# A change to a kernel

A Trainium2 kernel in raw Bass. Each change is traced through the code before it is run; then its result is given, and at the end why.

## The inputs

From the reference program:

~~~python
D_MODEL = 1024
BATCH = 1
SEQ = 512
DEPTH = 2
DEC_BATCH = 8
DEC_SEQ = 4
PAST_LEN = 4096
PAGE_SIZE = 128
N_MIXERS = 2
N_LRU = (DEPTH + 1) // 2
N_GDN = DEPTH // 2
CONV_W = 4
LRU_WIDTH = D_MODEL
LRU_BLOCKS = 4
LRU_BW = LRU_WIDTH // LRU_BLOCKS
LRU_C = 8.0
GDN_HEADS = 8
GDN_DK = 128
GDN_DV = 128
GDN_QK = GDN_HEADS * GDN_DK
GDN_VW = GDN_HEADS * GDN_DV
GDN_CONV_DIM = 2 * GDN_QK + GDN_VW
GDN_IN_DIM = GDN_CONV_DIM + GDN_VW + 2 * GDN_HEADS
GDN_CHUNK = 64
MEM_LEN = 256
XA_HEADS = 4
XA_HD = D_MODEL // XA_HEADS
D_FF = 3 * D_MODEL
N_EXPERTS = 8
TOP_K = 2
D_FF_EXPERT = D_FF // 2
DN_ALPHA = (2 * DEPTH) ** 0.25
DN_BETA = (8 * DEPTH) ** -0.25
LN_EPS = 1e-5
RMS_EPS = 1e-6
kernel_name = "hybrid_rglru_gdn_memxattn_decode_step"
~~~

The reference program's inputs, by name, type and shape:

~~~text
x_prompt: float32 [1, 512, 1024]
x_sample: float32 [8, 4, 1024]
mem_prompt: float32 [1, 256, 1024]
state_lru_h: float32 [1, 8, 1024]
state_lru_conv: float32 [1, 8, 3, 1024]
state_gdn_s: float32 [1, 8, 8, 128, 128]
state_gdn_conv: float32 [1, 8, 3, 3072]
cache_mem_k: float32 [2, 8, 256, 4, 256]
cache_mem_v: float32 [2, 8, 256, 4, 256]
ln_g: float32 [2, 3, 1024]
ln_b: float32 [2, 3, 1024]
xa_wq: float32 [2, 1024, 1024]
xa_wk: float32 [2, 1024, 1024]
xa_wv: float32 [2, 1024, 1024]
xa_wo: float32 [2, 1024, 1024]
lru_w_in: float32 [1, 1024, 2048]
lru_conv_w: float32 [1, 4, 1024]
lru_conv_b: float32 [1, 1024]
lru_gate_w: float32 [1, 4, 256, 512]
lru_gate_b: float32 [1, 4, 512]
lru_lambda: float32 [1, 1024]
lru_w_out: float32 [1, 1024, 1024]
gdn_w_in: float32 [1, 1024, 4112]
gdn_conv_w: float32 [1, 4, 3072]
gdn_a_log: float32 [1, 8]
gdn_dt_bias: float32 [1, 8]
gdn_norm_g: float32 [1, 128]
gdn_w_out: float32 [1, 1024, 1024]
ffn_w_gu: float32 [1, 1024, 6144]
ffn_w_down: float32 [1, 3072, 1024]
moe_router: float32 [1, 1024, 8]
moe_w_gu: float32 [1, 8, 1024, 3072]
moe_w_down: float32 [1, 8, 1536, 1024]
~~~

## The kernel

This version passes the check below. Parts that the changes do not touch are left out, as marked.

~~~python
import concourse.bass as bass
from concourse import mybir
from contextlib import ExitStack
P = 128
D, KT = 1024, 8
TP, NB, TS = 512, 8, 4
NS = NB * TS
T = TP + NS
HT = T // 2
CW, HIST = 4, 3
EXTP = HIST + TP
SEG = HIST + TS
# ... lines 13 to 16 left out
GH, C, NC = 8, 128, 4
NT = NC + 1
NE, FF, FT = 8, 1536, 12
# ... lines 20 to 23 left out
CAPS = (208, 192, 168, 160, 144, 136, 128, 128)
# ... lines 25 to 28 left out
WIDE = 4
SPLITS = 4
TBANK = (5, 6, 7, 0, 1, 2, 3, 5, 6, 7)
EARLY = 3
BLK = 4
ALPHA = float((2 * NL) ** 0.25)
LRU_C = 8.0
RAW, PIECES, PACE = 4, 4, 2
# ... lines 37 to 75 left out
def repeat(eng, n, body, chain=None, inner=None):
# ... lines 77 to 82 left out
    start, before = chain.base + chain.k, chain.total
    chain.base, chain.k = start, 0
    body(0)
    length = chain.total - before
# ... lines 87 to 92 left out
    chain.base, chain.k, chain.total = start + n * length, 0, before + n * length
def ge(eng, sem, val):
    if isinstance(val, int) and val <= 0:
        return
    eng.wait_ge(sem, val)
def trunk(nc, I, O):
    F, R = mybir.dt.float32, mybir.dt.float32r
    ALU, ACT, AX = mybir.AluOpType, mybir.ActivationFunctionType, mybir.AxisListType
    MUL, ADD, SUB = ALU.mult, ALU.add, ALU.subtract
    ds = bass.ds
    with ExitStack() as ctx:
        def sb(name, shape, dt=F):
            return ctx.enter_context(nc.sbuf_tensor(name, shape, dt))
        def sem(name):
            return ctx.enter_context(nc.semaphore(name))
        x = sb("x", [P, KT, T])
        at_x = nc.sbuf_base
        base_x = at_x - 4 * KT * T
        flat = lambda v: v.rearrange("p a b -> p (a b)")
        xh = sb("xh", [P, KT, T], R)
        xl = sb("xl", [P, KT, T], R)
# ... lines 114 to 119 stand in the diff
        hh = sb("hh", [P, FT, T], R)
        hl = sb("hl", [P, FT, T], R)
        WORK = 15200
        work = sb("work", [P, WORK])
        base_work = nc.sbuf_base - 4 * WORK
        lnsq = sb("lnsq", [P, 2, T])
        lnr = sb("lnr", [P, T])
        ps = ctx.enter_context(nc.psum_tensor("ps", [P, 8, 512], F))
        moe_x = nc.alloc_sbuf_tensor_at("moe_x", [P, 2 * KT * T], F, offset=at_x)
        moe_h = nc.alloc_sbuf_tensor_at("moe_h", [P, 2 * FT * T], F, offset=at_h)
        moe_wh = nc.alloc_sbuf_tensor_at("moe_wh", [P, SPLITS, KT, P], R, offset=at_x)
        moe_wl = nc.alloc_sbuf_tensor_at("moe_wl", [P, SPLITS, KT, P], R, offset=at_x + 4 * SPLITS * KT * P)
        rows_x = nc.dram_tensor("rows_x", (ROWS, D), F, kind="Internal").ap()
        rows_y = nc.dram_tensor("rows_y", (ROWS, D), F, kind="Internal").ap()
        def carve(arena=work, room=WORK):
            at = [0]
            def take(*shape):
                n = 1
                for s in shape:
                    n *= s
# ... lines 140 to 159 left out
        w_in = [sem(f"w_in{j}") for j in range(RAW)]
        w_split = sem("w_split")
        w_used = sem("w_used")
# ... lines 163 to 198 left out
        m_wh, WH = lru_gate_full, 4 * BLK
        m_wl, WL = lru_gate_ev, 4 * BLK
# ... lines 201 to 222 left out
        d_kk, d_arg, d_dt, d_bl, d_pt, d_pte, d_ut, d_ute, d_wt, d_wte = (
            sem("d_kk"), sem("d_arg"), sem("d_dt"), sem("d_bl"), sem("d_pt"), sem("d_pte"),
            sem("d_ut"), sem("d_ute"), sem("d_wt"), sem("d_wte"))
        d_vn, d_vne, d_o, d_s, d_oe = sem("d_vn"), sem("d_vne"), sem("d_o"), sem("d_s"), sem("d_oe")
        d_svt, d_svte, d_svn, d_svne, d_so, d_sds, d_ssn, d_kdm = (
            sem("d_svt"), sem("d_svte"), sem("d_svn"), sem("d_svne"), sem("d_so"), sem("d_sds"), sem("d_ssn"),
            sem("d_kdm"))
        d_osq, d_oss, d_olog, d_ostd, d_on, d_yh, d_yl, d_sout = (
            sem("d_osq"), sem("d_oss"), sem("d_olog"), sem("d_ostd"), sem("d_on"), sem("d_yh"), sem("d_yl"), sem("d_sout"))
# ... lines 232 to 244 left out
        S_O = [S_Q[0] + 8, None]
# ... lines 246 to 253 left out
        S_MOE = S_O[1] + 8
        W_MOE = W_Q1 + 16
        assert S_MOE == W_MOE and W_MOE + NE * 36 == SLOTS
# ... lines 257 to 286 left out
        own = bass.AP(A_own.tensor, A_own.offset, [A_own.ap[0], [NB * NS, KT], [NS + TS, NB], [1, TS]])
        crossed = ps[:, 3, 0:2 * P].rearrange("p (a h t) -> p h a t", a=2, h=XH)
        high, low = (v[:, :, TP:T].rearrange("p (h a) t -> p h a t", a=2) for v in (xh, xl))
        tk = carve()
        F_s, F_h, F_g = tk(2, T), tk(2, T), tk(T)
        R_l, R_m = tk(NT, 8), tk(NT, 8)
        R_i = tk(NT, 8).bitcast(mybir.dt.uint32)
        R_f, R_w, R_g, R_o, R_row = tk(NT, 8), tk(NT, 2), tk(NT, NE), tk(NT, NE), tk(T)
        R_over = tk(1).bitcast(mybir.dt.int32)
        R_sel, R_cum, R_sl, R_tmp = tk(NT + 1, 8), tk(NT + 1, 8), tk(NT, 8), tk(NT, 8)
        R_limit, R_base, R_key, R_km, R_kf, R_start, R_ov = tk(8), tk(8), tk(8), tk(8), tk(8), tk(8), tk(8)
        R_ki = tk(8).bitcast(mybir.dt.uint32)
        R_perm, R_pb = tk(NE, 8), tk(NE, 8)
        R_mix, R_gp = tk(NT, NE * 8), tk(NT, NE)
        R_at = tk(2, NT)
        R_slot = tk(2, NT).bitcast(mybir.dt.uint32)
        M_tri = tk(P)
        C_st, C_mv, C_rs, C_nb = tk(NT, 12), tk(NT, 2), tk(NT, 1), tk(NT, 1)
        M_half, M_sum, M_hf = tk(2, CMAX), tk(2, CMAX), tk(2, CMAX)
        tk(-(M_hf.offset - work[:, :].offset) % 8)
        M_x1 = tk(2 * KT * CMAX)
        M_hs = tk(2 * FT * CMAX)
        moe_x0 = nc.alloc_sbuf_tensor_at("moe_x0", [P, 2 * KT * CMAX], R, offset=base_x)
# ... lines 310 to 315 stand in the diff
        Z_turned = lnr
        Z_at, Z_w, Z_wl = R_g.rearrange("p a b -> p (a b)")[:, 0:2 * NT].rearrange("p (m t) -> p m t", m=2), R_f.rearrange("p a b -> p (a b)")[:, 0:2 * NT].rearrange("p (m t) -> p m t", m=2), R_o.rearrange("p a b -> p (a b)")[:, 0:2 * NT].rearrange("p (m t) -> p m t", m=2)
        Z_slot = R_i.rearrange("p a b -> p (a b)")[:, 0:2 * NT].rearrange("p (m t) -> p m t", m=2)
        def rows_of(r):
            c = CAPS[r]
            if r < WIDE:
                return (moe_x0, moe_x1)[r % 2][:, 0:2 * KT * c].rearrange("p (k a c) -> p k a c", a=2, c=c)
            return (flat(x), M_x1)[r % 2][:, 0:KT * c].rearrange("p (k c) -> p k c", c=c)
        def hidden_of(r):
            c = CAPS[r]
            if r < WIDE:
                return moe_hs[:, 0:2 * FT * c].rearrange("p (f a c) -> p f a c", a=2, c=c)
            return M_hs[:, 0:FT * c].rearrange("p (f c) -> p f c", c=c)
        tk = carve(moe_h, 2 * FT * T)
        T_x, M_in, M_y = tk(NT, D), [tk(2, D), tk(2, D)], tk(2, D)
        M_s, M_yt = tk(2, CMAX), tk(2, CMAX)
        tk = carve(moe_x, 2 * KT * T)
        Y_in = [(tk(D), tk(D)) for _ in range(NC)] + [(M_in[0][:, 0, :], M_in[0][:, 1, :])]
        tk = carve()
        G_eg, G_vb, G_dt, G_at = tk(2, T), [tk(NT, P) for _ in range(2)], [tk(NC, P) for _ in range(2)], [tk(NC, P) for _ in range(2)]
        G_u, G_bl, G_pt = [tk(NC, P) for _ in range(2)], tk(NC, P), tk(NC, P)
# ... lines 337 to 356 left out
        own_s = [bass.AP(v.tensor, v.offset, [v.ap[0], [NS + TS, NB], [1, TS]]) for v in spread]
# ... lines 358 to 364 left out
        def _(sp):
            def load(t, shift):
                for j in range(RAW):
                    ge(sp, w_used, t * RAW + (j + 1 - RAW))
                    sp.dma_start(raw[:, j:j + 1, :, :], I["weights"][ds(t * RAW + (j + shift), 1)].rearrange(
                        "o p (k c) -> p o k c", k=KT)).then_inc(w_in[j], 16)
            def turns(slot, n, dram):
                t0 = slot // RAW
                load(t0, dram - slot)
                if n > RAW:
                    with sp.Fori(t0 + 1, t0 + n // RAW) as t:
                        load(t, dram - slot)
            def cache(l):
                for i in range(RING, PAIRS):
                    sp.wait_ge(c_used, PAIRS * l + i - RING + 1)
                    sp.dma_start(A_ring[i % RING], I["cache"][l, 2 * i:2 * i + 2].rearrange("i p c -> p i c")).then_inc(
                        c_in[i % RING], 16)
            load(0, W_KV0)
            sp.wait_ge(w_in[0], 16)
            sp.dma_start(x[:, :, :], I["xT"]).then_inc(ld_x, 16)
# ... lines 385 to 397 left out
                if l == 0:
                    turns(S_KV1[1], 4, W_KV1 + 4)
                    turns(S_FFN, HALVES * 36, W_FFN)
                    turns(S_KV1[2], 4, W_KV1 + 8)
                    turns(S_GDN, 4 * GH + 8, W_GDN)
                    turns(S_KV1[3], 4, W_KV1 + 12)
            sp.wait_ge(r_dve, ORDER)
            held = [sp.value_load(R_ki[0:1, r:r + 1], min_val=0, max_val=NE - 1) for r in range(NE)]
            def expert_slot(n):
                r, q = divmod(n, 36)
                j = (S_MOE + n) % RAW
                sp.dma_start(raw[:, j:j + 1, :, :], I["weights"][ds(held[r] * 36 + (W_MOE + q), 1)].rearrange(
                    "o p (k c) -> p o k c", k=KT)).then_inc(w_in[j], 16)
            for n in range(RAW):
                sp.wait_ge(w_used, S_MOE + n + 1 - RAW)
                expert_slot(n)
            sp.wait_ge(r_dve, COUNTED)
            over = sp.value_load(R_over[0:1, 0:1], min_val=0, max_val=1)
            with sp.If(over > 0):
                for n in range(RAW, NE * 36):
                    sp.wait_ge(w_used, S_MOE + n + 1 - RAW)
# ... lines 419 to 429 stand in the diff
        def _(pool):
            nc.gpsimd.memset(flat(lnsq)[:, 0:D], 0.0).then_inc(zeroed, 1)
            pool.wait_ge(ld_tab, 16)
            one_col = tc("ones", 0, 1).to_broadcast((P, KT * P // PIECES))
            def split(t, direct, offset, ahead=False):
                for j in range(RAW):
                    pool.wait_ge(w_in[j], t * 16 + 16)
                    if not ahead:
                        ge(pool, w_used, t * RAW + (j + 1 - PACE - (direct if j < PACE else 0)))
                    h1, l1, r1 = wh[:, j], wl[:, j], raw[:, j]
                    for q in range(PIECES):
                        k0, k1 = q * KT // PIECES, (q + 1) * KT // PIECES
                        nc.gpsimd.tensor_tensor(flat(h1[:, k0:k1]), flat(r1[:, k0:k1]), one_col, MUL).then_inc(pool_hi, 1)
                    for q in range(PIECES):
                        k0, k1 = q * KT // PIECES, (q + 1) * KT // PIECES
                        pool.wait_ge(pool_hi, PIECES * t * RAW + (PIECES * (j - offset) + q + 1))
                        low = nc.gpsimd.tensor_tensor(flat(l1[:, k0:k1]), flat(r1[:, k0:k1]), flat(h1[:, k0:k1]).bitcast(F), SUB)
                    low.then_inc(w_split, 1)
            def turns(slot, n, direct, offset, ahead=False):
                t0 = slot // RAW
                split(t0, direct, offset, ahead)
                if n > RAW:
                    with pool.Fori(t0 + 1, t0 + n // RAW) as t:
                        split(t, 0, offset)
# ... lines 454 to 460 left out
            turns(S_Q[1], S_MOE - S_Q[1], 4, 32, ahead=True)
            pool.wait_ge(r_dve, COUNTED)
            over = pool.value_load(R_over[0:1, 0:1], min_val=0, max_val=1)
            with pool.If(over > 0):
                turns(S_MOE, NE * 36, 0, 32)
            with pool.Else():
# ... lines 467 to 483 left out
                def hidden_parts(r, f):
                    c, n = CAPS[r], r * FT + f
                    own = hidden_of(r)
                    pool.wait_ge(m_hf, HF + n + 1)
                    nc.gpsimd.tensor_copy(own[:, f, 0, :], M_hf[:, f % 2, 0:c]).then_inc(m_hp, 1)
                    pool.wait_ge(m_hp, HP0 + 2 * n + 1)
                    nc.gpsimd.tensor_tensor(own[:, f, 1, :], M_hf[:, f % 2, 0:c], own[:, f, 0, :].bitcast(F), SUB).then_inc(m_hp, 1)
# ... lines 491 to 494 left out
                for r in range(NE):
                    c, b = CAPS[r], BASE[r]
                    if r + 1 < WIDE:
# ... lines 498 to 507 left out
                    if r + 1 < WIDE:
# ... lines 509 to 520 left out
        def _(pe):
            mm = nc.tensor.matmul
            def lin_steps(slot, direct, par_, i, ah, al, fresh=None, per=6, signals=(ln_xh, ln_xl)):
                pe.wait_ge(w_split, slot + (1 - direct))
                c = 0
                for n, (w, a) in enumerate(((wh, ah), (wl, ah), (wh, al))):
                    for k in range(KT):
                        if fresh is not None and n != 1:
                            pe.wait_ge(signals[n // 2], fresh + k + 1)
                        for h in range(2):
# ... lines 531 to 533 left out
                            if c == 6 * KT:
                                last.then_inc(w_used, 1)
                            if c % per == 0:
                                yield
            def opening(slot, direct, ah, al, tiles, signals):
                parts = ((wh, ah), (wl, ah), (wh, al))
                for s in range(2):
                    pe.wait_ge(w_split, slot + s + (1 - direct))
# ... lines 542 to 551 left out
                for s in range(2):
# ... lines 553 to 559 left out
                    last.then_inc(w_used, 1)
# ... lines 561 to 563 left out
            def linear(slot, direct, ah, al, freed, base, fresh=None, opened=False):
                if fresh is not None:
                    pairs = [lin_steps(slot + s, direct, s, s, ah, al, fresh=fresh, per=2 * KT) for s in range(2)]
# ... lines 567 to 572 left out
                for s in range(2 if opened or fresh is not None else 0, 8):
                    if s >= 2:
                        pe.wait_ge(freed, base + s - 1)
                    lin_tile(slot + s, direct, s % RAW, s % 2, ah, al)
# ... lines 577 to 606 left out
            def kv(l, lo, hi):
                if lo == 12 * l:
                    pe.wait_ge(mem_in, 16 if l == 0 else 64)
                for t in range(lo, hi):
                    if l == 0 and 8 <= t < 12 and t % 4 < 2:
                        pe.wait_ge(lru_gelu, 2 + t % 4 + 1)
                    elif l == 0 and t >= 12 and t % 4 < 2:
                        pe.wait_ge(lru_gelu, 6 + t % 4 + 1)
                    elif t >= 2:
                        pe.wait_ge(kv_ev, 16 * l + t - 1)
                    slot = kv_at(l, t)
                    pe.wait_ge(w_in[slot % RAW], 16 * (slot // RAW + 1))
                    b, q = 2 * (t % 2), slot % RAW
                    if t < 8:
                        for k in range(KT):
                            last = mm(ps[:, b, 0:MEM], raw[:, q, k, :], A_mem[:, k, :], start=(k == 0), stop=(k == KT - 1))
                    else:
                        for mt in range(MT):
                            for k in range(KT):
                                last = mm(ps[:, b, mt * P:(mt + 1) * P], A_mem[:, k, mt * P:(mt + 1) * P], raw[:, q, k, :],
                                          start=(k == 0), stop=(k == KT - 1))
                    last.then_inc(w_used, 1)
            def attention(l):
# ... lines 630 to 660 left out
                for h in range(XH):
# ... lines 662 to 665 left out
                    elif h == 1:
                        scores(3)
                    elif h == 3:
# ... lines 669 to 679 left out
                    elif h == 2:
# ... lines 681 to 683 left out
                    elif h == 3:
# ... lines 685 to 704 left out
            def experts(n, slot, direct, e0, first_ln):
                def one(e):
                    e36, e12, e8 = e * 36 + slot, (e + e0) * FT, (e + e0) * KT
# ... lines 708 to 733 left out
                    def down(g):
                        for q in range(4 * FT):
                            d, f = divmod(q, FT)
                            s, k = divmod(q, KT)
# ... lines 738 to 748 left out
                            if k == KT - 1:
                                last.then_inc(w_used, 1)
# ... lines 751 to 878 left out
            def sample_state(h):
                pe.wait_ge(d_kdm, h + 1)
# ... lines 881 to 886 left out
            def head(h):
# ... lines 888 to 892 left out
                pe.wait_ge(d_bl, h + 1)
# ... lines 894 to 940 left out
                for c in range(NC):
# ... lines 942 to 949 left out
                    elif c == 1:
                        sample_v(h)
                    elif c == 2:
# ... lines 953 to 986 left out
            opening(S_GOUT, 28, hh, hl, range(GH - 1), (d_yh, d_yl))
# ... lines 988 to 991 left out
            def turn_tokens(lo, hi):
                for i in range(lo, hi):
                    hf, tt = divmod(i, NT)
# ... lines 995 to 1041 left out
            def turn(r, d):
# ... lines 1043 to 1046 left out
                elif d == 0 and r + 1 < NE:
                    if r + 1 < WIDE:
# ... lines 1049 to 1056 left out
                pe.wait_ge(r_dve, SHARED + 1)
                pe.wait_ge(m_xe, KT // 2 * NE)
                for tt in range(NT):
                    n = P if tt < NC else NS
                    last = nc.tensor.transpose(ps[:, 6 + tt // NC, (tt % NC) * P:(tt % NC) * P + n], Z_share[0:n, tt, :], ident[0:n, 0:n])
                last.then_inc(r_pe, 1)
            def last_products(tt):
                n = P if tt < NC else NS
                for hf in range(2):
                    if tt >= 2:
                        pe.wait_ge(c_stat, tt - 1)
                    last = mm(ps[0:n, 4 + 2 * (tt % 2) + hf, :], Z_turned[:, tt * P:tt * P + n], M_y[:, 0, 512 * hf:512 * hf + 512],
                              start=True, stop=True)
                last.then_inc(r_pe, 1)
            def expert(r):
                c, e12, e36 = CAPS[r], r * FT, S_MOE + r * 36
                own, hid = rows_of(r), hidden_of(r)
                pe.wait_ge(m_xe, KT // 2 * (r + 1))
                for q in range(24):
                    slot, g, j = e36 + q, q // 4, q % 4
                    if j % 2 == 0:
# ... lines 1078 to 1086 stand in the diff
                        turn(r - 1, KT - 2)
                    if q == 3 and r:
                        turn(r - 1, KT - 1)
                    if q == 5 and r == NE - 1:
                        turn_shares()
                if r + 1 < NE:
                    expert_rows(r + 1)
                pe.wait_ge(m_h, (r - WIDE + 1) * FT)
                for q in range(KT * FT):
# ... lines 1096 to 1105 stand in the diff
                    if f == FT // 2 and d:
                        turn(r, d - 1)
            def in_parts(bank, rel, k, moving, first, last_one):
                c = moving.shape[-1]
                mm(ps[:, bank, 0:2 * c], moe_wh[:, rel % SPLITS, k, :], moving.rearrange("p a c -> p (a c)"),
                   start=first, stop=False)
                return mm(ps[:, bank, 0:c], moe_wl[:, rel % SPLITS, k, :], moving[:, 0, :], start=False, stop=last_one)
            def wide_expert(r):
                own, hid, base = rows_of(r), hidden_of(r), r * 36
                pe.wait_ge(m_xl, XL + KT // 2 * (r + 1))
                for q in range(24):
                    f, j = q // 2, q % 2
                    if j == 0:
                        if r or f >= 2:
                            pe.wait_ge(m_sum, SUM + r * FT + f - 1)
                    if r and q < 4:
                        pe.wait_ge(m_yt, KT * r - 3 + q)
                    pe.wait_ge(m_wl, WL + base + q + 1)
                    for k in range(KT):
                        last = in_parts(2 * (f % 2) + j, base + q, k, own[:, k], k == 0, k == KT - 1)
                    last.then_inc(w_used, 1)
# ... lines 1127 to 1130 left out
                for q in range(KT * FT):
                    d, f = divmod(q, FT)
                    rel, k = base + 24 + q // KT, q % KT
                    if k == 0:
                        pe.wait_ge(m_wl, WL + rel + 1)
                    if q == 0:
                        pe.wait_ge(m_sum, SUM + r * FT + FT - 1)
                    elif f == 0 and d == 2:
                        pe.wait_ge(m_sum, SUM + r * FT + FT)
                    elif f == 0 and d >= 4:
# ... lines 1141 to 1143 left out
                    last = in_parts(d % 4, rel, k, hid[:, f], f == 0, f == FT - 1)
                    if k == KT - 1:
                        last.then_inc(w_used, 1)
# ... lines 1147 to 1150 left out
            with pe.If(over > 0):
# ... lines 1152 to 1156 left out
                experts(NE, S_MOE, 32, HALVES, 5)
                pe.wait_ge(f_y, KT * (HALVES + NE))
                last_norm(5)
            with pe.Else():
                first_rows()
                for r in range(NE):
                    (wide_expert if r < WIDE else expert)(r)
# ... lines 1164 to 1183 left out
        def _(act):
            A = nc.scalar.activation
            s = Serial(act, act_chain)
            act.dma_start(A_mem, I["memT"].rearrange("p (a b) -> p a b", b=MEM)).then_inc(mem_in, 16)
            act.wait_ge(mem_in, 16)
            act.dma_start(tab[:, :], I["tables"]).then_inc(ld_tab, 16)
            act.dma_start(par[:, :], I["params"]).then_inc(ld_par, 16)
            lgw = I["lru_gate"]
            def gate_weights(b):
                act.dma_start(L_gw, lgw[b].rearrange("p (a b) -> p a b", a=KT)).then_inc(lru_gw_in, 16)
            def kv(l, t):
                act.wait_ge(w_used, kv_at(l, t) + 1)
                if l == 1 and t < 4:
                    s(A(A_st[:, t, :], ps[:, 2 * (t % 2), 0:MEM], ACT.Copy), kv_ev, 16 * l + t + 1)
                elif t < 8:
                    s(A(A_k[:, t, :], ps[:, 2 * (t % 2), 0:MEM], ACT.Copy), kv_ev, 16 * l + t + 1)
                else:
                    s(A(A_v[:, :, (t - 8) * P:(t - 7) * P], ps[:, 2 * (t % 2), 0:MEM].rearrange("p (a b) -> p a b", b=P),
                        ACT.Copy), kv_ev, 16 * l + t + 1)
# ... lines 1203 to 1206 left out
            for k in range(KT):
                s(A(xh[:, k, :], x[:, k, :], ACT.Copy), x_split_h, k + 1)
# ... lines 1209 to 1273 left out
            def piece(l, i):
                act.dma_start(A_ring[i], I["cache"][l, 2 * i:2 * i + 2].rearrange("i p c -> p i c")).then_inc(c_in[i], 16)
            def attention(l):
                for t in range(8):
                    act.wait_ge(w_used, S_Q[l] + t + 1)
                    s(A(two(A_q[:, t, :]), pair(t % 2), ACT.Copy, scale=XD ** -0.5), q_ev, 8 * l + t + 1)
# ... lines 1280 to 1286 left out
                for h in range(XH):
# ... lines 1288 to 1291 left out
                    s(A(A_pt, ps[:, 6:8, :], ACT.Copy), pa_pt, n + 1)
# ... lines 1293 to 1297 left out
                    if h == 3:
                        act.wait_ge(c_used, PAIRS * (l + 1))
                        s(A(A_so, ps[:, 2, 0:XD], ACT.Copy), ss_act, 4 * l + S_OUT)
                        act.wait_ge(ss_pe, 2 * l + S_OUTT)
                        s(A(high, crossed, ACT.Copy), ss_act, 4 * l + S_HIGH)
                    act.wait_ge(pa_o, n + 1)
                    s(A(xh[:, 2 * h:2 * h + 2, 0:TP], ps[:, 0:2, :], ACT.Copy), pa_oh, n + 1)
                    if h == 1:
                        act.wait_ge(ss_pe, 2 * l + S_PROBT)
                        s(A(own, ps[:, 3, 0:MT * P].rearrange("p (g b c) -> p g b c", g=KT, b=NB), ACT.Copy), ss_act, 4 * l + S_SPREAD)
            def experts(n, slot, e0, gated):
                def one(e):
                    e36, e12 = e * 36 + slot, (e + e0) * FT
                    def up(g):
                        for j in range(2):
                            act.wait_ge(w_used, e36 + g * 4 + (2 * j + 1))
# ... lines 1314 to 1316 left out
                            s(A(hh[:, ds(g * 2 + j, 1), :], F_h[:, j:j + 1, :], ACT.Copy), f_hh, e12 + g * 2 + (j + 1))
# ... lines 1318 to 1322 left out
            def ext(b):
                for j in range(2):
                    act.wait_ge(w_used, S_LRU[b] + j + 1)
                    ge(act, lru_cst, 2 * b + j - 1)
                    s(A(L_ext[:, j, HIST:HIST + HT], ps[:, 2 * j, 0:HT], ACT.Copy))
                    s(A(L_ext[:, j, HIST + HT:HIST + TP], ps[:, 2 * j + 1, 0:TP - HT], ACT.Copy))
                    s(A(L_ext[:, j, EXTP:EXT].rearrange("p (a b) -> p a b", b=SEG)[:, :, HIST:SEG],
                        ps[:, 2 * j + 1, TP - HT:HT].rearrange("p (a b) -> p a b", b=TS), ACT.Copy),
                      lru_ext, 2 * b + j + 1)
            def gelu(b):
                for j in range(2):
                    act.wait_ge(w_used, S_LRU[b] + 2 + j + 1)
# ... lines 1335 to 1353 left out
            def high_part(b, j):
                act.wait_ge(lru_dve, 6 * b + j + 5)
                s(A(hh[:, 2 * b + j, :], L_b[:, j, :], ACT.Copy), lru_yh, 2 * b + j + 1)
# ... lines 1357 to 1388 left out
            act.wait_ge(w_used, S_LOUT + 8)
# ... lines 1390 to 1407 left out
            def ext(h, j):
                act.wait_ge(w_used, S_GDN + 4 * h + j + 1)
                ge(act, d_conv, 3 * (h - 1) + j + 1)
                s(A(G_ext[:, j, HIST:HIST + HT], ps[:, 0, 0:HT], ACT.Copy))
                s(A(G_ext[:, j, HIST + HT:HIST + TP], ps[:, 1, 0:TP - HT], ACT.Copy))
                s(A(G_ext[:, j, EXTP:EXT].rearrange("p (a b) -> p a b", b=SEG)[:, :, HIST:SEG],
                    ps[:, 1, TP - HT:HT].rearrange("p (a b) -> p a b", b=TS), ACT.Copy), d_ext, 3 * h + j + 1)
            def conv_state(h):
                ge(act, d_cso, 16 * h)
                s(A(G_cst[:, :, 0:HIST], G_ext[:, :, TP:EXTP], ACT.Copy))
                for j in range(3):
                    s(A(G_cst[:, j, HIST:].rearrange("p (a b) -> p a b", b=HIST),
                        G_ext[:, j, EXTP:EXT].rearrange("p (a b) -> p a b", b=SEG)[:, :, TS:SEG], ACT.Copy))
                act.dma_start(O["gdn_conv"][h].rearrange("p (a b) -> p a b", a=3), G_cst).then_inc(d_cso, 16)
            def gate_z(h):
                act.wait_ge(w_used, S_GDN + 4 * h + 4)
                ge(act, d_on, h - 2)
                s(A(two(G_z[h % 3]), pair(0), ACT.Silu), d_z, h + 1)
            def rows(h):
                ge(act, d_at, h)
                for r, dst in enumerate((G_gc, G_be)):
                    act.dma_start(dst, I["scratch"][r, h:h + 1, :].to_broadcast((P, T))).then_inc(d_row, 16)
            def history(h):
                ge(act, d_conv, 3 * (h - 1) + 1)
                act.dma_start(G_hist, I["gdn_hist"][h].rearrange("p (a b) -> p a b", a=3)).then_inc(d_hist, 16)
# ... lines 1433 to 1452 left out
            def state_in(h):
                ge(act, d_sout, 32 * h)
                act.dma_start(G_s0, I["gdn_s0"][h].rearrange("p (a b) -> p a b", a=NB)).then_inc(d_s0, 16)
# ... lines 1456 to 1466 left out
            def out_high(h):
                act.wait_ge(d_on, h + 1)
                s(A(hh[:, h, :], G_ot, ACT.Copy), d_yh, h + 1)
# ... lines 1470 to 1476 left out
            for r in range(2):
                act.dma_start(I["scratch"][r], B_r[r][0:GH, :]).then_inc(row_st, 16)
# ... lines 1479 to 1500 left out
            def head(h):
# ... lines 1502 to 1535 left out
                s(A(own_s[0], ps[:, 5, 0:NS].rearrange("p (a b) -> p a b", b=TS), ACT.Copy, scale=-1.0))
                s(A(G_wt, ps[:, 4, :].rearrange("p (a b) -> p a b", b=P), ACT.Copy, scale=-1.0), d_wte, h + 1)
                for c in range(NC):
                    act.wait_ge(d_vn, h * NC + (c + 1))
                    s(A(G_vn[:, c % 2, :], ps[:, 6, c * P:(c + 1) * P], ACT.Copy), d_vne, h * NC + (c + 1))
                    if c == 0:
                        act.wait_ge(d_svt, h + 1)
                        s(A(G_strips[h % 2], ps[:, 5, 0:2 * P].rearrange("p (a b) -> p a b", b=P), ACT.Copy), d_svte, h + 1)
                    if c == 1:
                        act.wait_ge(d_svn, h + 1)
                        s(A(G_svn[0:NS, :], ps[0:NS, 5, 256:384], ACT.Copy), d_svne, h + 1)
# ... lines 1547 to 1564 left out
            act.dma_start(A_mem, I["memT"].rearrange("p (a b) -> p a b", b=MEM)).then_inc(mem_in, 16)
# ... lines 1566 to 1568 left out
            act.wait_ge(w_used, S_GOUT + 8)
# ... lines 1570 to 1576 left out
            act.dma_start(IOTA, I["places"]).then_inc(ld_x, 16)
            for i in range(2 * NT):
                hf, tt = divmod(i, NT)
                w = P if tt < NC else NS
                act.wait_ge(t_tr, i + 1)
                s(A(T_x[0:w, tt, 512 * hf:512 * hf + 512], ps[0:w, TBANK[i], :], ACT.Copy), t_h, i + 1)
            act.wait_ge(r_dve, DIFFERENCE)
            s(A(R_w[:, :, 0:1], R_w[:, :, 0:1], ACT.Exp), r_act, EXPONENT)
            def expert_rows(r):
# ... lines 1586 to 1588 left out
                own = rows_of(r)
                for i in range(KT // 2):
                    if r == 0:
                        act.wait_ge(r_pe, GATHERED + i + 1)
                    s(A(own[:, 2 * i:2 * i + 2, 0, :] if r < WIDE else own[:, 2 * i:2 * i + 2, :],
                        ps[:, 4 + i, 0:2 * CMAX].rearrange("p (a b) -> p a b", b=CMAX)[:, :, 0:c], ACT.Copy),
                      m_xe, KT // 2 * r + i + 1)
            def evict(r, d):
                act.wait_ge(w_used, S_MOE + r * 36 + 24 + ((d + 1) * FT + KT - 1) // KT)
                if d >= 2:
                    act.wait_ge(m_tr, r * KT + d - 1)
                elif r:
                    act.wait_ge(m_tr, (r - 1) * KT + KT - 1 + d)
                s(A(M_yt[:, d % 2, 0:CAPS[r]], ps[:, 2 + d % 2, 0:CAPS[r]], ACT.Copy), m_yt, r * KT + d + 1)
            def expert(r):
                c, e12, e36 = CAPS[r], r * FT, S_MOE + r * 36
                for f in range(FT):
                    act.wait_ge(w_used, e36 + 2 * f + 2)
                    ge(act, m_h, e12 - WIDE * FT + f - 1)
                    s(A(M_s[:, f % 2, 0:c], ps[:, f % 2, 0:c], ACT.Silu), m_silu, e12 + f + 1)
                if r + 1 < NE:
                    expert_rows(r + 1)
                for d in range(KT):
                    evict(r, d)
# ... lines 1613 to 1621 stand in the diff
                for f in range(FT):
                    n = 2 * f + 1
                    act.wait_ge(w_used, S_MOE + base + n + 1)
                    if r and f == 0:
                        act.wait_ge(m_yt, KT * r)
                    s(A(M_half[:, :, 0:c], ps[:, 2 * (f % 2):2 * (f % 2) + 2, c:2 * c], ACT.Copy), m_half, HALF + r * PER + f + 1)
                    if f < FT - 1:
                        high_weights(base + n - 1 + SPLITS)
                    act.wait_ge(m_sum, SUM + e12 + f + 1)
                    s(A(M_s[:, f % 2, 0:c], M_sum[:, 0, 0:c], ACT.Silu), m_silu, e12 + f + 1)
                    if f < FT - 1:
                        high_weights(base + n + SPLITS)
                f = FT - 1
                act.wait_ge(m_hf, HF + e12 + f + 1)
                act.wait_ge(m_hp, HP0 + 2 * (e12 + f))
                s(A(own[:, f, 0, :], M_hf[:, f % 2, 0:c], ACT.Copy), m_hp, HP0 + 2 * (e12 + f) + 1)
                high_weights(base + 22 + SPLITS)
                high_weights(base + 23 + SPLITS)
                if r + 1 < NE:
                    expert_rows(r + 1)
                d = 0
                for n in range(24, 36):
                    if d < KT and n + 1 == 24 + ((d + 1) * FT + KT - 1) // KT:
                        act.wait_ge(w_used, S_MOE + base + n + 1)
                        s(A(M_half[:, d % 2, 0:c], ps[:, d % 4, c:2 * c], ACT.Copy), m_half, HALF + r * PER + FT + d + 1)
                        d += 1
                    high_weights(base + n + SPLITS)
            act.wait_ge(r_dve, COUNTED)
            over = act.value_load(R_over[0:1, 0:1], min_val=0, max_val=1)
            def columns(tt):
# ... lines 1652 to 1659 left out
                if tt >= NC - 1:
                    act.wait_ge(m_sum, SUM + WIDE * FT + tt - NC + 2)
                act.dma_start(O["y"][:, :, tt * P:tt * P + n], x[:, :, tt * P:tt * P + n]).then_inc(out_done, 16)
            with act.If(over > 0):
                for k in range(KT):
                    s(A(xh[:, k, :], x[:, k, :], ACT.Copy), ln_xh, KT * (NLN - 2) + k + 1)
                act.wait_ge(r_row, 2)
                act.dma_start(I["scratch"][0], R_row[0:NE, :]).then_inc(row_st, 16)
                act.wait_ge(row_st, 48)
                def gate_row(e, first):
                    if not first:
                        act.wait_ge(f_h, (e + HALVES) * FT)
                    act.dma_start(F_g, I["scratch"][0, ds(e, 1), :].to_broadcast((P, T))).then_inc(g_in, 16)
                def one(e):
                    gate_row(e, isinstance(e, int))
                    e36, e12 = e * 36 + S_MOE, (e + HALVES) * FT
                    def up(g):
                        for j in range(2):
                            act.wait_ge(w_used, e36 + g * 4 + (2 * j + 1))
# ... lines 1679 to 1681 left out
                            s(A(hh[:, ds(g * 2 + j, 1), :], F_h[:, j:j + 1, :], ACT.Copy), f_hh, e12 + g * 2 + (j + 1))
# ... lines 1683 to 1685 left out
            with act.Else():
                s = Serial(act, act_chain2)
                for n in range(SPLITS):
                    high_weights(n)
                expert_rows(0)
                for r in range(NE):
                    (wide_expert if r < WIDE else expert)(r)
# ... lines 1693 to 1703 left out
        def _(dve):
            V = nc.vector
            s = Serial(dve, dve_chain)
            def split_low(dst, src, hi, sm, val):
                s(V.tensor_tensor(dst, src, hi.bitcast(F), SUB), sm, val)
# ... lines 1709 to 1713 left out
            def layer_norm(n):
# ... lines 1715 to 1719 left out
                s(V.tensor_tensor(two(lnr[:, :]), pair(2), two(lnsq[:, 0, :]), SUB))
# ... lines 1721 to 1744 left out
            def add_square(t, n):
                if t:
                    dve.wait_ge(z_pw, KT * n + t + 1)
                    add = V.tensor_tensor(lnsq[:, 1, :], lnsq[:, 1, :], lnr[:, :], ADD)
                    s(add, *((z_acc, (KT - 2) * n + t) if t < KT - 1 else (z_sq, n + 1)))
            def residual(slot, n):
                done = (0, 1, 1, 2, 3)[n]
                for t in range(8):
                    if n == 3:
                        s(V.tensor_tensor(x[:, t, :], xh[:, t, :].bitcast(F), xl[:, t, :].bitcast(F), ADD))
                    dve.wait_ge(w_used, slot + t + 1)
# ... lines 1756 to 1759 left out
            def attention(l):
                s(V.memset(A_own, 0.0))
                dve.wait_ge(q_ev, 8 * (l + 1))
                s(V.tensor_copy(own, A_q[:, :, TP:T].rearrange("p g (b c) -> p g b c", c=TS)), ss_dve, 4 * l + S_QUERY)
# ... lines 1764 to 1769 left out
                for h in range(XH):
# ... lines 1771 to 1782 left out
                    if h == 3:
                        dve.wait_ge(ss_act, 4 * l + S_HIGH)
                        s(V.tensor_tensor(low, crossed, high.bitcast(F), SUB), ss_dve, 4 * l + S_LOW)
                    dve.wait_ge(pa_oh, n + 1)
                    s(V.tensor_tensor(xl[:, 2 * h:2 * h + 2, 0:TP], ps[:, 0:2, :], xh[:, 2 * h:2 * h + 2, 0:TP].bitcast(F), SUB),
                      pa_ol, n + 1)
            def experts(n, slot, e0, gated, n_ln):
                def one(e):
                    e36, e12, e8 = e * 36 + slot, (e + e0) * FT, (e + e0) * KT
                    if gated:
                        dve.wait_ge(g_in, e * 16 + 16)
                    def up(g):
                        for j in range(2):
                            dve.wait_ge(w_used, e36 + g * 4 + (2 * j + 2))
# ... lines 1797 to 1801 left out
                            split_low(hl[:, ds(g * 2 + j, 1), :], F_h[:, j:j + 1, :], hh[:, ds(g * 2 + j, 1), :],
# ... lines 1803 to 1805 left out
                    for d in range(KT):
                        dve.wait_ge(w_used, e36 + (24 + ((d + 1) * FT + KT - 1) // KT))
# ... lines 1808 to 1839 left out
            def conv(ext, acc, out, w, bias, taps=range(CW), done=()):
                if 0 in taps and bias is None:
                    s(V.tensor_scalar(acc, ext[:, 0:CONV], w(0), None, MUL))
                elif 0 in taps:
# ... lines 1844 to 1926 left out
            def argument(h):
                dve.wait_ge(d_row, 32 * (h + 1))
                for c in range(NC):
                    s(V.scalar_tensor_tensor(G_dt[h % 2][:, c, :], G_gc[:, c * P:(c + 1) * P], G_cols[:, c, 0, h:h + 1], mincl, SUB, ALU.min))
                s(V.scalar_tensor_tensor(G_sdt[0:NS, h % 2, :], G_gc[0:NS, TP:T], G_cols[0:NS, NC, 0, h:h + 1], tc("smincl")[0:NS, :], SUB, ALU.min),
# ... lines 1932 to 1946 left out
            def weights(h):
# ... lines 1948 to 1952 left out
            def first_level(h):
                s(V.tensor_tensor(G_sbl[0:NS, :], G_sdt[0:NS, h % 2, :], tc("levels", 0, NS)[0:NS, :], MUL))
                s(V.tensor_tensor(G_bl, G_dt[h % 2], tc("levels", 0, P).unsqueeze(1).to_broadcast((P, NC, P)), MUL), d_bl, h + 1)
                s(V.tensor_tensor(G_su[0:NS, h % 2, :], ident[0:NS, 0:NS], G_sbl[0:NS, :], SUB))
                s(V.tensor_tensor(G_u[h % 2], idb, G_bl, SUB), d_ute, h * LEVELS + 1)
# ... lines 1958 to 1967 left out
            def out_norm(h):
                dve.wait_ge(d_ostd, h + 1)
                s(V.tensor_tensor(G_ot, G_ot, G_ors[:, :], MUL))
                s(V.scalar_tensor_tensor(G_ot, G_ot, pc("ng"), G_z[h % 3], MUL, MUL), d_on, h + 1)
            def out_low(h):
                dve.wait_ge(d_yh, h + 1)
                split_low(hl[:, h, :], G_ot, hh[:, h, :], d_yl, h + 1)
# ... lines 1975 to 1989 left out
            for lo, hi, w in ((0, TP, C), (TP, T, TS)):
# ... lines 1991 to 1993 left out
                s(V.tensor_tensor(v3, v0[:, :, w - 1:w].to_broadcast((GH, n, w)), v0, SUB), *((b_dve, SUMS) if lo else ()))
# ... lines 1995 to 2016 left out
            weights(0)
            first_level(0)
            convolve(1, 2, 0, 2)
            def head(h):
# ... lines 2021 to 2024 left out
                s(V.tensor_tensor(G_st[0:NS, :], ident[0:NS, 0:NS], ps[0:NS, 7, 320:320 + NS], SUB))
                s(V.tensor_tensor(G_t, idb, b4(5), SUB), d_tt, h * (LEVELS - 1) + 1)
                if h:
                    out_state(h - 1)
                for v in range(1, LEVELS):
# ... lines 2030 to 2037 left out
                    if v < LEVELS - 1:
                        dve.wait_ge(d_ut, h * (LEVELS - 2) + v)
                        s(V.tensor_tensor(G_t, G_t, b4(5), SUB), d_tt, h * (LEVELS - 1) + (v + 1))
# ... lines 2041 to 2044 left out
                    if small:
                        s(V.tensor_tensor(G_su[0:NS, p, :], G_su[0:NS, p, :], ps[0:NS, 7, 384:384 + NS], SUB))
                    s(V.tensor_tensor(G_u[p], G_u[p], b4(6), SUB), d_ute, h * LEVELS + (v + 1))
# ... lines 2048 to 2066 left out
                if nxt:
                    weights(h + 1)
                    first_level(h + 1)
                ge(dve, d_sout, h * 32)
                for c in range(NC):
# ... lines 2072 to 2077 left out
                    if c == 0:
                        s(V.tensor_tensor(G_kdm[0:NS, :, :], G_kd[p][0:NS, NC:NT, :].to_broadcast((NS, NB, P)),
                                          tc("smask")[0:NS, :].unsqueeze(2).to_broadcast((NS, NB, P)), MUL), d_kdm, h + 1)
# ... lines 2081 to 2097 left out
            dve.wait_ge(w_used, S_O[1] + 1)
# ... lines 2099 to 2113 left out
            s(V.tensor_tensor(R_w[:, :, 0:1], R_m[:, :, 1:2], R_m[:, :, 0:1], SUB), r_dve, DIFFERENCE)
# ... lines 2115 to 2124 left out
            s(V.scalar_tensor_tensor(R_key, ps[:, 4, NT * 8:(NT + 1) * 8], 8.0, pc("iota"), MUL, SUB))
# ... lines 2126 to 2151 left out
            def shares():
                rw = R_w.rearrange("p t m -> p m t")
                for m in range(2):
                    s(V.tensor_scalar(Z_at[:, m, :], R_at[:, m, :], float(BASE[NE - 1]), None, SUB))
                    s(V.tensor_scalar(Z_wl[:, m, :], Z_at[:, m, :], 0.0, None, ALU.is_ge))
                    s(V.tensor_tensor(Z_wl[:, m, :], Z_wl[:, m, :], rw[:, 1 - m, :], MUL))
                    s(V.tensor_tensor(Z_w[:, m, :], rw[:, 1 - m, :], Z_wl[:, m, :], SUB))
# ... lines 2159 to 2170 left out
                    dve.wait_ge(m_out, OUT_BY[r - 1])
                s(V.tensor_copy(M_y[:, 0:n, d * P:(d + 1) * P], ps[:, 4 + d % 2, 0:n * P].rearrange("p (a b) -> p a b", b=P)),
                  m_ye, r * KT + d + 1)
            def expert(r):
                c, e12, own = CAPS[r], r * FT, hidden_of(r)
                for f in range(FT):
                    dve.wait_ge(m_silu, e12 + f + 1)
                    s(V.tensor_tensor(own[:, f, :], M_s[:, f % 2, 0:c], ps[:, f % 2, c:2 * c], MUL), m_h, e12 - WIDE * FT + f + 1)
                    if f == 0 and r == WIDE:
                        turned(r - 1, KT - 2)
                    if f == 1 and r:
                        turned(r - 1, KT - 1)
                    if r == NE - 1 and f == 4:
                        dve.wait_ge(r_pe, SHARED_T + 1)
                        s(V.tensor_copy(Z_turned[:, 0:TP], ps[:, 6, :]))
                        s(V.tensor_copy(Z_turned[:, TP:T], ps[:, 7, 0:NS]), r_dve, SHARED + 2)
                    if r == NE - 1 and f >= FT - NT:
                        combine(f - (FT - NT))
                for d in range(KT - 1):
                    turned(r, d)
            def low_weights(n):
# ... lines 2192 to 2198 stand in the diff
                    for i in range(KT // 2):
                        dve.wait_ge(m_xe, KT // 2 * r + i + 1)
                        s(V.tensor_tensor(own[:, 2 * i:2 * i + 2, 1, :],
                                          ps[:, 4 + i, 0:2 * CMAX].rearrange("p (a b) -> p a b", b=CMAX)[:, :, 0:c],
                                          own[:, 2 * i:2 * i + 2, 0, :].bitcast(F), SUB), m_xl, XL + KT // 2 * r + i + 1)
            def wide_expert(r):
                c, e12, base = CAPS[r], r * FT, r * 36
                own = hidden_of(r)
                for f in range(FT):
                    n = 2 * f + 1
                    dve.wait_ge(m_half, HALF + r * PER + f + 1)
                    if f:
                        dve.wait_ge(m_silu, e12 + f)
                    s(V.tensor_tensor(M_sum[:, :, 0:c], ps[:, 2 * (f % 2):2 * (f % 2) + 2, 0:c], M_half[:, :, 0:c], ADD), m_sum, SUM + e12 + f + 1)
                    if f < FT - 1:
                        low_weights(base + n - 1 + SPLITS)
                    dve.wait_ge(m_silu, e12 + f + 1)
                    if f >= 2:
                        dve.wait_ge(m_hp, HP0 + 2 * (e12 + f - 1))
                    s(V.tensor_tensor(M_hf[:, f % 2, 0:c], M_s[:, f % 2, 0:c], M_sum[:, 1, 0:c], MUL), m_hf, HF + e12 + f + 1)
                    if f in (0, 2) and r:
                        turned(r - 1, KT - 2 + f // 2)
                    if f < FT - 1:
                        low_weights(base + n + SPLITS)
                f = FT - 1
                dve.wait_ge(m_hp, HP0 + 2 * (e12 + f) + 1)
                s(V.tensor_tensor(own[:, f, 1, :], M_hf[:, f % 2, 0:c], own[:, f, 0, :].bitcast(F), SUB), m_hp, HP0 + 2 * (e12 + f + 1))
                low_weights(base + 22 + SPLITS)
                low_weights(base + 23 + SPLITS)
# ... lines 2228 to 2230 left out
                for n in range(24, 36):
                    if d < KT and n + 1 == 24 + ((d + 1) * FT + KT - 1) // KT:
# ... lines 2233 to 2235 left out
                        elif r:
# ... lines 2237 to 2241 left out
                    low_weights(base + n + SPLITS)
            over = dve.value_load(R_over[0:1, 0:1], min_val=0, max_val=1)
            with dve.If(over > 0):
# ... lines 2245 to 2258 left out
                experts(NE, S_MOE, HALVES, True, 5)
                last_norm(5)
            with dve.Else():
# ... lines 2262 to 2269 left out
                for n in range(SPLITS):
# ... lines 2271 to 2273 left out
                for r in range(NE):
                    (wide_expert if r < WIDE else expert)(r)
                    if r == WIDE:
# ... lines 2277 to 2289 left out
                def normalise(tt):
                    n = P if tt < NC else NS
                    dve.wait_ge(c_rstd, tt + 1)
                    s(V.tensor_scalar(T_x[0:n, tt, :], T_x[0:n, tt, :], C_mv[0:n, tt, 0:1], C_rs[0:n, tt, :], SUB, MUL),
                      c_norm, tt + 1)
                def half_columns(tt):
                    n = P if tt < NC else NS
                    dve.wait_ge(c_tr, 2 * tt + 2)
                    for i in range(4):
                        k = 4 + i
                        s(V.tensor_scalar(x[:, k, tt * P:tt * P + n], ps[:, 2 * (tt % 2) + 1, i * P:i * P + n],
                                          pc("lng", 40 + k, 41 + k), pc("lnb", 40 + k, 41 + k), MUL, ADD),
                          *((m_sum, SUM + WIDE * FT + tt - NC + 2) if i == 3 else ()))
# ... lines 2303 to 2313 left out
def kernel(**inputs):
# ... lines 2315 to 2344 left out
    weights = np.concatenate(order, 0)
# ... lines 2346 to 2381 left out
    ins = {
        "xT": feat(np.concatenate([g["x_prompt"].reshape(TP, D), g["x_sample"].reshape(NS, D)], 0)),
        "weights": weights, "params": par, "tables": tab, "lru_gate": gw,
# ... lines 2385 to 2396 left out
    I = {k: nc.dram_tensor(k, v.shape, f32, kind="ExternalInput").ap() for k, v in ins.items()}
    O = {k: nc.dram_tensor("out_" + k, v, f32, kind="ExternalOutput").ap() for k, v in outs.items()}
    I["scratch"] = nc.dram_tensor("scratch", (2, GH, T), f32, kind="Internal").ap()
    trunk(nc, I, O)
# ... lines 2401 to 2413 left out
~~~

## The check

Each version is built for the chip and then run in the instruction-level simulator with its race detector on. The run must end, and the outputs must be finite and agree with the reference within bounds. A version can fail by a data race, a semaphore race, a deadlock, NaN or inf, wrong values, a read of memory that it has not written, or a refusal by the build. The simulator fills memory that was never written with NaN and refuses most reads of bytes that still belong to an earlier tile.

## Change 1, to the kernel above

~~~diff
--- before.py
+++ after.py
@@ -114,6 +114,7 @@
         raw = sb("raw", [P, RAW, KT, P])
         wl = nc.alloc_sbuf_tensor_at("wl", [P, RAW, KT, P], R, offset=nc.sbuf_base - 4 * RAW * KT * P)
         wh = sb("wh", [P, RAW, KT, P], R)
+        eraw = nc.alloc_sbuf_tensor_at("eraw", [P, 2 * RAW, KT, P], F, offset=nc.sbuf_base - 8 * RAW * KT * P)
         par = sb("par", [P, NPAR])
         tab = sb("tab", [P, NTAB])
         at_h = nc.sbuf_base
@@ -310,6 +311,10 @@
         moe_x1 = nc.alloc_sbuf_tensor_at("moe_x1", [P, 2 * KT * CMAX], R, offset=base_work + 4 * (M_x1.offset - work[:, :].offset))
         moe_hs = nc.alloc_sbuf_tensor_at("moe_hs", [P, 2 * FT * CMAX], R, offset=base_work + 4 * (M_hs.offset - work[:, :].offset))
         M_pick = M_hs[:, 0:NT * CMAX].rearrange("p (t c) -> p t c", c=CMAX)
+        def arrived(n):
+            if n % (2 * RAW) < RAW:
+                return w_in[n % RAW], 16 * (S_MOE // RAW + n // (2 * RAW) + 1)
+            return (d_bl, d_yl, d_on, d_kdm)[n % RAW], GH + 16 * (n // (2 * RAW) + 1)
         IOTA = flat(lnsq)[:, 6 * P:6 * P + CAP]
         Z_share = flat(lnsq)[:, 0:NT * P].rearrange("p (t c) -> p t c", c=P)
         Z_tmp = flat(lnsq)[:, NT * P:NT * P + P]
@@ -419,11 +424,17 @@
                     expert_slot(n)
             with sp.Else():
                 for n in range(RAW, NE * 36):
-                    if n - RAW < WIDE * 36:
-                        sp.wait_ge(m_wl, WL + n + 1 - RAW)
+                    before = n - 2 * RAW
+                    if before < 0:
+                        sp.wait_ge(w_used, S_MOE)
+                    elif before < WIDE * 36:
+                        sp.wait_ge(m_wl, WL + before + 1)
                     else:
-                        sp.wait_ge(w_used, S_MOE + n + 1 - RAW)
-                    expert_slot(n)
+                        sp.wait_ge(w_used, S_MOE + before + 1)
+                    r, q = divmod(n, 36)
+                    j = n % (2 * RAW)
+                    sp.dma_start(eraw[:, j:j + 1, :, :], I["weights"][ds(held[r] * 36 + (W_MOE + q), 1)].rearrange(
+                        "o p (k c) -> p o k c", k=KT)).then_inc(arrived(n)[0], 16)
             sp.end_ifs()
             sp.wait_ge(out_done, 16 * N_OUT)
         @nc_block.gpsimd
@@ -1078,9 +1089,9 @@
                         ge(pe, m_h, (r - WIDE) * FT + g * 2 + (j // 2 - 1))
                     if r == WIDE and q in (0, 2):
                         pe.wait_ge(m_yt, KT * r - 3 + q // 2)
-                    pe.wait_ge(w_in[slot % RAW], 16 * (slot // RAW + 1))
+                    pe.wait_ge(*arrived(slot - S_MOE))
                     for k in range(KT):
-                        last = mm(ps[:, j // 2, (j % 2) * c:(j % 2 + 1) * c], raw[:, slot % RAW, k, :], own[:, k, :],
+                        last = mm(ps[:, j // 2, (j % 2) * c:(j % 2 + 1) * c], eraw[:, (slot - S_MOE) % (2 * RAW), k, :], own[:, k, :],
                                   start=(k == 0), stop=(k == KT - 1))
                     last.then_inc(w_used, 1)
                     if q == 1 and r == WIDE:
@@ -1096,10 +1107,10 @@
                     d, f = divmod(q, FT)
                     slot, k = e36 + 24 + q // KT, q % KT
                     if k == 0:
-                        pe.wait_ge(w_in[slot % RAW], 16 * (slot // RAW + 1))
+                        pe.wait_ge(*arrived(slot - S_MOE))
                     if f == 0 and d >= 2:
                         pe.wait_ge(m_yt, r * KT + (d - 1))
-                    last = mm(ps[:, 2 + d % 2, 0:c], raw[:, slot % RAW, k, :], hid[:, f, :],
+                    last = mm(ps[:, 2 + d % 2, 0:c], eraw[:, (slot - S_MOE) % (2 * RAW), k, :], hid[:, f, :],
                               start=(f == 0), stop=(f == FT - 1))
                     if k == KT - 1:
                         last.then_inc(w_used, 1)
@@ -1613,9 +1624,9 @@
             def high_weights(n):
                 if n < WIDE * 36:
                     slot = S_MOE + n
-                    act.wait_ge(w_in[slot % RAW], 16 * (slot // RAW + 1))
+                    act.wait_ge(*arrived(n))
                     act.wait_ge(w_used, S_MOE if n < SPLITS else slot + 1 - SPLITS)
-                    s(A(moe_wh[:, n % SPLITS], raw[:, slot % RAW], ACT.Copy), m_wh, WH + n + 1)
+                    s(A(moe_wh[:, n % SPLITS], eraw[:, n % (2 * RAW)], ACT.Copy), m_wh, WH + n + 1)
             def wide_expert(r):
                 c, e12, base = CAPS[r], r * FT, r * 36
                 own = hidden_of(r)
@@ -2192,7 +2203,7 @@
                 if n < WIDE * 36:
                     slot = S_MOE + n
                     dve.wait_ge(m_wh, WH + n + 1)
-                    s(V.tensor_tensor(moe_wl[:, n % SPLITS], raw[:, slot % RAW], moe_wh[:, n % SPLITS].bitcast(F), SUB), m_wl, WL + n + 1)
+                    s(V.tensor_tensor(moe_wl[:, n % SPLITS], eraw[:, n % (2 * RAW)], moe_wh[:, n % SPLITS].bitcast(F), SUB), m_wl, WL + n + 1)
             def low_rows(r):
                 if r < WIDE:
                     c, own = CAPS[r], rows_of(r)
~~~

### Trace

1. The diff, in order:
- New `eraw`, [128, 8, 8, 128] fp32, at `nc.sbuf_base - 8 * RAW * KT * P`, declared after `raw`, `wl`, `wh`.
- New `arrived(n)`: gives `w_in[n % 4]`, or one of `d_bl, d_yl, d_on, d_kdm`, with a wait value.
- SP's Else branch: waits for slot n-8, loads into `eraw[:, n % 8]`, increments the `arrived` semaphore.
- PE `expert`, both halves: `wait_ge(*arrived(...))`, and the stationary operand comes from `eraw`.
- ACT `high_weights` and DVE `low_weights`: read `eraw[:, n % 8]`; ACT waits on `arrived(n)`.

2. Bytes of `eraw`. `raw` is 4·8·128·4 = 16384 bytes per partition. `wl` is put at `sbuf_base - 16384`, so it is `raw`'s own bytes. `wh` takes the next 16384. After it, `sbuf_base - 32768` is the start of `raw`, and `eraw` is 8·8·128·4 = 32768 bytes. So `eraw[0:4]` is `raw` (and `wl`), and `eraw[4:8]` is `wh`. It ends where `par` begins and adds no space.

3. Are the first four slots found under the new name? They are still loaded by `expert_slot(n)` into `raw[:, (S_MOE + n) % RAW]`. `turns(S_Q[1], S_MOE - S_Q[1], ...)` and `slot // RAW` work in whole groups of four, so S_MOE is taken as a multiple of 4 and n = 0..3 land in `raw[0..3]` = `eraw[0..3]`. Their waits are `arrived(0..3)` = `w_in[n]`, 16·(S_MOE/4 + 1), the old value 16·(slot//4 + 1). This agrees.

4. Values for later slots. n = 4..7: `d_bl, d_yl, d_on, d_kdm` at 8 + 16. n = 8: `w_in[0]` at 16·(S_MOE/4 + 2), its second MoE load. n = 12: `d_bl` at 8 + 32. Middle, n = 148: 148 % 8 = 4, `d_bl` at 8 + 16·19; loads 4, 12, ..., 148 number 19. Last, n = 287: 287 % 8 = 7, `d_kdm` at 8 + 16·36; loads 7, 15, ..., 287 number 36. SP increments `arrived(n)[0]` by 16 for every n from 4. Counts match.

5. Is each borrowed semaphore at 8 when the DMAs start? `first_level(0)` plus `first_level(h + 1)` under `nxt` gives `d_bl` h+1, eight in all. `out_low` gives `d_yl` h+1, `out_norm` gives `d_on` h+1, and the c == 0 block gives `d_kdm` h+1. With GH = 8 each ends at 8, matching the constant.

6. Could an old increment or wait on these four be unordered with the new DMA increments? SP passes `wait_ge(w_used, S_MOE)` before the n = 4 load. PE's printed `wait_ge(d_bl, h + 1)` and `wait_ge(d_kdm, h + 1)` stand on its queue before the GOUT matmuls. `opening(S_GOUT, 28, hh, hl, range(GH - 1), (d_yh, d_yl))` takes `d_yl`. `d_on` is awaited by ACT in `gate_z` and `out_high`, which produces `d_yh`, also taken by PE. All precede PE's later `w_used` increments up to S_MOE, and SP has additionally waited on `r_dve` COUNTED. No printed use of these names comes later. Lines that could alias them are left out.

7. Mixed use of one semaphore. The Trainium skill's DMA page advises a dedicated DMA semaphore, 0 at first DMA use, and waits in multiples of 16. Here it starts at 8 and waits for 8 + 16k. Does that break the meaning? The warning there concerns partial counts: only the full 16 means landed. With 8 already settled, 24 needs all sixteen increments of the one load in flight. The next load on the same semaphore, n + 8, is issued only after slot n was consumed, so no two loads fill one count. The arithmetic holds. Whether a tool objects to the style is not shown by any line.

8. Is `wh` free when SP loads n = 4..7? Old writers: Pool `split`, into `h1 = wh[:, j]`, for slots below S_MOE. Old readers: Pool's low part, and PE's `lin_steps`, `opening` and the `down` part of `experts`. `lin_steps` signals `w_used` at c == 48, i.e. after 3·8·2 products, including the third `(wh, al)` pass. PE waits for `w_split`, which Pool puts on the last low piece of a slot, after waiting `pool_hi` for each high piece. The Trainium skill says matmuls complete in program order, so `w_used >= S_MOE` covers every PE read and, through `w_split`, the Pool work. In the Else branch Pool's printed work touches `hidden_of` and `M_hf`, not `wh`; the split for S_MOE onward is only under `over > 0`. Lines 467 to 483 are left out.

9. Reuse of each eighth slot, wide part. n = 8: before = 0, SP waits `m_wl >= WL + 1`. `low_weights(0)` reads `eraw[0]` after `m_wh`, which ACT posts after its own read, so one wait covers both readers. n = 143: before = 135, same form. n = 151: before = 143 < 144, the last wide slot, still `m_wl`, so slot 7 of `eraw` is finished.

10. Reuse, narrow part. n = 152: before = 144, SP waits `w_used >= S_MOE + 145`. PE signals `w_used` once per slot in order, 24 in the first loop and 12 in the second, so this is the last read of slot 144. n = 287: before = 279, `w_used >= S_MOE + 280`. In `expert(4)`, q = 0 reads `eraw[:, 144 % 8 = 0]`, and load 144 went to slot 0; the down half at rel = 24 + q//8 uses the same rule. Same-slot overwrite is closed.

11. Can the order stall? SP waits for slot 0 split before load 8; `high_weights(0)` needs only load 0 and `w_used` S_MOE. `high_weights(4)` needs load 4 and `w_used` S_MOE + 1, and load 4 needs only S_MOE. Each wait points to an earlier slot, and the depth grows from 4 to 8, so nothing that ran before is held later, save that n = 4..7 now wait on S_MOE, which PE reaches without MoE slots.

12. Operand legality. `eraw` is fp32 as `raw` was; shapes [128, 8, 128] are unchanged for ACT, DVE and PE. The DMA destination keeps 128 partitions and one slot. The `over > 0` branch still uses `expert_slot`, `raw` and `w_in` alone, and its counts are untouched.

13. Forecast: a pass is expected. The riskiest access is the load of n = 4..7 into `wh`'s bytes; it is closed by `sp.wait_ge(w_used, S_MOE)`. The remaining doubt is the DMA count placed on compute semaphores that start at 8, and unseen aliases of those four names.

Verdict before the run: it passes the check (chance of passing: 77 in 100).

### Result

The version read memory that it had not written, or went out of bounds.

~~~text
RuntimeError: Attempt to read data for sbuf tensor eraw_50 (id: 12) accessed memory that's potentially conflicting with
  - raw (line 105, 
~~~

## Trying a fix

The refused read is of `eraw_50`, id 12; the conflict named is `raw`. Line 105 belongs to `raw`'s entry and is the return inside `sb`; the rest is cut. Before `over` is known, `expert_slot` loads n = 0..3 under the name `raw`. The change made `high_weights` and `low_weights` read those bytes as `eraw[:, 0..3]`, the same addresses, which nothing has yet written as `eraw`. Step 3 matched addresses and counts, but not the name that wrote last. ACT's read for n = 0 comes first; DVE's has the same slip. Each read must use its writer's tensor. The loads must stay in `raw`, since the `over > 0` branch reads them there, so both readers select `raw` for n < RAW. PE's `expert` starts at n = 144 and needs no change.

~~~diff
--- before.py
+++ after.py
@@ -1627,5 +1627,6 @@
                     act.wait_ge(*arrived(n))
                     act.wait_ge(w_used, S_MOE if n < SPLITS else slot + 1 - SPLITS)
-                    s(A(moe_wh[:, n % SPLITS], eraw[:, n % (2 * RAW)], ACT.Copy), m_wh, WH + n + 1)
+                    src = raw[:, slot % RAW] if n < RAW else eraw[:, n % (2 * RAW)]
+                    s(A(moe_wh[:, n % SPLITS], src, ACT.Copy), m_wh, WH + n + 1)
             def wide_expert(r):
                 c, e12, base = CAPS[r], r * FT, r * 36
@@ -2204,5 +2205,6 @@
                     slot = S_MOE + n
                     dve.wait_ge(m_wh, WH + n + 1)
-                    s(V.tensor_tensor(moe_wl[:, n % SPLITS], eraw[:, n % (2 * RAW)], moe_wh[:, n % SPLITS].bitcast(F), SUB), m_wl, WL + n + 1)
+                    src = raw[:, slot % RAW] if n < RAW else eraw[:, n % (2 * RAW)]
+                    s(V.tensor_tensor(moe_wl[:, n % SPLITS], src, moe_wh[:, n % SPLITS].bitcast(F), SUB), m_wl, WL + n + 1)
             def low_rows(r):
                 if r < WIDE:
~~~

Slots 0..3 are now read as `raw`, and every later slot is written and read as `eraw`. Loads 4..7 touch only `wh`'s bytes; load 8 overwrites slot 0 after `m_wl` shows both readers done. Addresses, waits, counts and space stay the same. The first fault stopped the run early, so a conflict over the four borrowed semaphores, or an alias of them in left-out lines, may still show. That is the main doubt. Chance of passing: 82 in 100.

The patched version passed the check.

The run confirms that reading n = 0..3 as `raw` is accepted, and that nothing hidden behind the first stop fails the check; the patched version was not run on a chip. The patch only quiets the check: engines touch the same bytes behind the same waits. It gives up nothing of the change, since all eight places stay in use. The ACT and DVE hunks were not tested alone.

## Why change 1 failed

The deciding rule is the checker's, stated with the check: most reads are refused while their bytes still belong to another tensor. Before the change, `expert_slot` wrote `raw` and both readers named `raw`, so writer and reader agreed.

Only the checker objects: by the offsets and waits in the code, the same bytes would hold the awaited weights under either name. No run on a chip was made.

The trace in hindsight. Step 3 met the exact place. It asked whether the first four slots are found "under the new name", then answered with addresses and semaphore values. It assumed that equal bytes suffice, although the printed check says otherwise.

The kernel before the change overlays too, but `wl` is written by Pool as `wl` before PE reads it, and `raw` is read as `raw`.

Step 13 therefore named the wrong access as riskiest: slots 4 to 7 are written as `eraw` before they are read, and slots 0 to 3 are not. Its other doubt, DMA counts on semaphores that start at 8, did not come true: the patched version keeps them and passes.

Step 6 also reached too far for `d_yl`, and for `d_on` by way of `d_yh`: `opening` is given `range(GH - 1)`, seven heads, so the printed line does not show PE taking the eighth. Its conclusion does not need that: DVE makes all the old increments of the four semaphores before it reaches COUNTED, and SP waits for `r_dve` at COUNTED before it issues these loads. An increment ordered after those that a `wait_ge` counted does not race with that wait. The recounts in steps 4, 9 and 10 hold. The exception in step 11 is not one: before the change the loads n = 4..7 waited on `m_wl`, which already needs `w_used` at S_MOE through `high_weights`, so they are not held later.

To carry over. When a new tensor is laid over existing ones, find for each read of the shared bytes, under the old name or the new, the last write before it, and check that this write goes through the same name; equal addresses do not satisfy this checker.
